# A change to a kernel

A Trainium2 kernel in raw Bass. Each change is traced through the code before it is run; then its result is given, and at the end why.

## The inputs

From the reference program:

~~~python
D_MODEL = 1024
BATCH = 1
SEQ = 512
DEPTH = 1
N_META = 16
D_SSD = D_MODEL
D_CONF = D_MODEL
D_MIX = D_SSD + D_CONF
SSD_HEADDIM = 64
SSD_HEADS = D_SSD // SSD_HEADDIM
SSD_GROUPS = 4
SSD_HPG = SSD_HEADS // SSD_GROUPS
SSD_STATE = 128
SSD_CONV = 4
SSD_CHUNK = 128
D_XBC = D_SSD + 2 * SSD_GROUPS * SSD_STATE
CONF_KERNEL = 31
D_IN = D_SSD + D_XBC + SSD_HEADS + 2 * D_CONF
PEER_HEADS = 8
PEER_NKEYS = 128
PEER_EXPERTS = PEER_NKEYS * PEER_NKEYS
PEER_DKEY = 256
PEER_TOPK = 16
PEER_BLOCK = 256
EPS = 1e-5
HEAD_DIM = 64
N_Q_HEADS = 8
N_KV_HEADS = 2
Q_REP = N_Q_HEADS // N_KV_HEADS
ATTN_WIDTH = N_Q_HEADS * HEAD_DIM
KV_WIDTH = N_KV_HEADS * HEAD_DIM
WINDOW = 128
ATTN_BLOCK = 128
N_GMLP_GROUPS = 8
GMLP_WIDTH = D_MODEL - ATTN_WIDTH
GMLP_GROUP_DIM = GMLP_WIDTH // N_GMLP_GROUPS
CHUNK = 128
MIX_WIDTH = ATTN_WIDTH + GMLP_WIDTH
IN_WIDTH = ATTN_WIDTH + 2 * KV_WIDTH + 2 * GMLP_WIDTH
N_EXPERTS = 32
TOP_K = 4
D_FF = D_MODEL
SWIGLU_LIMIT = 7.0
SWIGLU_ALPHA = 1.702
def setup_inputs(seed=0):
    out = dict(first_inputs(seed))
    for name, value in second_inputs(seed + 1).items():
        if name != "x":
            out[name + "_2"] = value
    return out
def setup_inputs(seed=0):
    import zlib
    import numpy as np
    out = dict(_drawn_inputs(seed))
    spreads = {}
    factors = {'ssd_conv_b': 2.778,
     'ssd_D': 10.657,
     'conf_conv_b': 3.146,
     'conf_ln_g': 2.779,
     'conf_ln_b': 5.152,
     'b_in_2': 3.62,
     'sinks_2': 49.815,
     'ln_v_g_2': 6.527,
     'ln_v_b_2': 24.121,
     'b_spatial_2': 4.153,
     'b_router_2': 4.347,
     'b_gate_2': 8.0,
     'b_up_2': 8.0,
     'b_down_2': 6.364,
     'ln2_b_2': 2.852,
     'ssd_norm_w': 2.751,
     'norm_ffn_w': 2.884,
     'b_out_2': 2.699}
    for name, (base, spread) in spreads.items():
        noise = np.random.default_rng([zlib.crc32(name.encode()), seed]).standard_normal(out[name].shape)
        drawn = base * np.exp(spread * noise) if base else spread * noise
        out[name] = __import__('jax').numpy.asarray(drawn.astype(out[name].dtype))
    for name, factor in factors.items():
        out[name] = (out[name] * factor).astype(out[name].dtype)
    return out
~~~

## The kernel

This version passes the check below. Parts that the changes do not touch are left out, as marked.

~~~python
from contextlib import ExitStack
import concourse.bass as bass
from concourse import mybir
F32 = mybir.dt.float32
F32R = mybir.dt.float32r
I32 = mybir.dt.int32
U32 = mybir.dt.uint32
BF16 = mybir.dt.bfloat16
ACT = mybir.ActivationFunctionType
ALU = mybir.AluOpType
AX = mybir.AxisListType
P = 128
D = 1024
KD = D // P
T = 512
M = T // P
META = 16
TA = T + META
HALF = TA // 2
EPS = 1e-5
D_XBC = 2048
HEADS = 16
GROUPS = 4
XT = KD
# ... lines 25 to 32 left out
def chained(eng, sem, start=0):
    n = [start]
    def step(ins):
        n[0] += 1
        ins.then_inc(sem, 1)
        eng.wait_ge(sem, n[0])
    return step
# ... lines 40 to 50 left out
    def sb(self, name, shape, dt=F32):
        return self.ctx.enter_context(self.nc.sbuf_tensor(f"{self.name}_{name}", shape, dt))
    def ps(self, name, shape, dt=F32):
        return self.ctx.enter_context(self.nc.psum_tensor(f"{self.name}_{name}", shape, dt))
    def sem(self, name):
        self.sems.append(self.nc.alloc_semaphore(f"{self.name}_{name}"))
        return self.sems[-1]
    def block(self):
        return self.nc.Block()
# ... lines 60 to 80 left out
def stage_norm_in(nc, c, a):
    with Stage(nc, "norm") as s:
# ... lines 83 to 86 left out
        root = s.sb("root", [P, M + 1])
# ... lines 88 to 91 left out
        cleared, squared, rooted, scaled = (s.sem(n) for n in ("cleared", "squared", "rooted", "scaled"))
        chain, turned, copied, high, low = (s.sem(n) for n in ("chain", "turned", "copied", "high", "low"))
        def part(i):
            m = (M, *range(M))[i // 2]
            n, at = (P, META + m * P) if m < M else (META, 0)
            return n, slice(4 * (i % 2), 4 * (i % 2) + 4), slice(at, at + n)
        with s.block() as block:
            @block.sync
            def _(sp):
                for m in range(M):
                    sp.dma_start(x[:, m, :], tokens(a["x"][0])[:, m, :]).then_inc(loaded[m], 16)
                sp.dma_start(x[0:META, M, :], a["meta_tokens"]).then_inc(loaded[M], 16)
                sp.dma_start(wn[:], a["norm_mix_w"]).then_inc(wn_in, 16)
            @block.scalar
            def _(act):
# ... lines 107 to 115 left out
                for i in range(2 * (M + 1)):
                    n, ks, cols = part(i)
# ... lines 118 to 120 left out
            def _(dve):
# ... lines 122 to 132 left out
                for i in range(2 * (M + 1) + 1):
# ... lines 134 to 140 left out
                    if i >= 1:
                        n, ks, cols = part(i - 1)
# ... lines 143 to 159 left out
def stage_project(nc, c, a):
# ... lines 161 to 174 left out
    with Stage(nc, "proj") as s:
# ... lines 176 to 198 left out
        ps = s.ps("ps", [P, 8, 512])
        w_in_sem = [s.sem(f"w_in{b}") for b in range(RING)]
        high, low, dt_high, dt_low = (s.sem(n) for n in ("high", "low", "dt_high", "dt_low"))
        consts_in = s.sem("consts_in")
        pair_done = s.sem("pair_done")
        sig, a_out, g_ready, conv_end, tapped, chain = (s.sem(n) for n in ("sig", "a_out", "g_ready", "conv_end", "tapped", "chain"))
# ... lines 205 to 219 left out
        with s.block() as block:
# ... lines 221 to 237 left out
            def _(pool):
                for b in range(4):
                    pool.memset(raw[:, b, 0:CONV - 1], 0.0).then_inc(zeroed, 1)
                pool.wait_ge(dt_high, 1)
                pool.tensor_tensor(wdt_lo[:], wdt[:], wdt_hi[:].bitcast(F32), ALU.subtract).then_inc(dt_low, 1)
            @block.tensor
            def _(pe):
                def project_dt():
                    pe.wait_ge(dt_low, 1)
                    pe.wait_ge(*released(DT_JOB - 4))
                    for m in range(M + 1):
                        n, at = (META, 0) if m == 0 else (P, META + (m - 1) * P)
# ... lines 250 to 279 left out
            def _(act):
# ... lines 281 to 286 left out
                def first_tap(i):
                    act.wait_ge(g_ready, i + 1)
                    act.activation(c.yT[:, KD + i, :], gated[:, i % 2, 0:T], ACT.Identity, scale=taps[:, i, 0:1],
                                   bias=cbias[:, i:i + 1])
# ... lines 291 to 296 left out
                for n in range(JOBS):
# ... lines 298 to 312 left out
                    elif kind == "x":
# ... lines 314 to 317 left out
                        act.activation(acc[:, i % 4, :], raw[:, i % 4, 0:TA], ACT.Identity, scale=xtaps[:, i, 0:1],
                                       bias=xbias[:, i:i + 1]).then_inc(raw_tap, 1)
                    elif kind == "z":
                        act.activation(c.zT[:, i, 0:HALF - META], pair(n)[:, 0, META:HALF], ACT.Silu)
                        act.activation(c.zT[:, i, HALF - META:T], pair(n)[:, 1, :], ACT.Silu).then_inc(z_out, 1)
# ... lines 323 to 336 left out
            def _(dve):
# ... lines 338 to 342 left out
                dve.wait_ge(consts_in, 96)
                def dt_start():
                    dve.wait_ge(dt_done, 1)
                    dtp = ps[:, 7, 0:16 * (M + 1)].rearrange("p (m h) -> p m h", m=M + 1)
                    bias = dtb[:].unsqueeze(1).to_broadcast([P, M, HEADS])
# ... lines 348 to 365 left out
                def low_part(n):
                    dve.wait_ge(high, n + 1)
                    dve.tensor_tensor(w_lo[:, n % RING, :, :], w[n % RING], w_hi[:, n % RING, :, :].bitcast(F32),
                                      ALU.subtract).then_inc(low, 1)
# ... lines 370 to 386 left out
                def long_conv(i, part):
# ... lines 388 to 391 left out
                    for k in range(2 + part * SEG, min(2 + part * SEG + SEG, CK)):
                        out = y if k % 2 == 0 else odd[:]
                        if k % 2 in sums:
                            dve.wait_ge(tapped, sums[k % 2])
# ... lines 396 to 398 left out
                        sums[k % 2] = taps_done[0]
# ... lines 400 to 406 left out
                taps_done, sums = [0], {}
                for n in range(RING):
                    low_part(n)
                for i in range(ROUNDS):
                    if i < LAST:
                        gate(i)
                    for part in range(ROUND):
# ... lines 414 to 421 left out
                            dt_start()
                        if i == 2 and part == 1:
                            dt_finish()
# ... lines 425 to 481 stand in the diff
        alog = s.sb("alog", [P, HEADS])
        dsk = s.sb("dsk", [P, KD])
        nw = s.sb("nw", [P, KD])
        acs = s.sb("acs", [P, CH, HEADS])
        keep = s.sb("keep", [P, CH, HEADS])
        dec = s.sb("dec", [P, CH, HEADS])
        xdt = s.sb("xdt", [P, HEADS, 64])
        xw = s.sb("xw", [P, HEADS, 64])
        btok = s.sb("btok", [P, GROUPS, P])
        state = s.sb("state", [P, HEADS, 64])
# ... lines 492 to 512 stand in the diff
            @block.sync
            def _(sp):
# ... lines 515 to 522 stand in the diff
                pe.matmul(A_[:, 128:128 + CH * HEADS], c.ones[:], dta, start=True, stop=True).then_inc(cs_done, 1)
                def turn(ch):
                    at, n = cols(ch)
                    if ch > 0:
                        pe.wait_ge(s_ok, ch)
                    for h in range(2):
                        for k in range(4):
                            t = pe.transpose(X[0:n, h, k * P:(k + 1) * P], c.xbcT[:, 4 * h + k, at:at + n], c.ident[:])
                        t.then_inc(x_turned, 1)
                    if ch == M:
                        return
                    pe.wait_ge(cs_ok, 1) if ch == 0 else pe.wait_ge(b_taken, ch)
                    for g in range(GROUPS):
                        t = pe.transpose(A_[0:n, g * P:(g + 1) * P], c.xbcT[:, XT + g, at:at + n], c.ident[:])
                    t.then_inc(b_turned, 1)
                def new_state(ch):
                    n = cols(ch)[1]
                    pe.wait_ge(xw_ok, ch + 1)
                    pe.wait_ge(b_taken, ch + 1)
                    for g in range(GROUPS):
                        mm = pe.matmul(X[:, g // 2, (g % 2) * 256:(g % 2) * 256 + 256], btok[0:n, g, :],
                                       xw[0:n, 4 * g:4 * g + 4, :].rearrange("p h d -> p (h d)"), start=True, stop=True)
                    mm.then_inc(st_done, 1)
                def decays(n):
# ... lines 547 to 555 stand in the diff
                    if n >= 1:
# ... lines 557 to 562 stand in the diff
                decays(0)
                for n in range(16):
                    ch, g = n // 4 + 1, n % 4
                    if n + 1 < 16:
                        decays(n + 1)
                    pe.wait_ge(w_ok, n + 1)
                    pe.wait_ge(xdt_ok, ch + 1)
                    pe.wait_ge(s_ok, ch)
                    if n >= 2:
                        pe.wait_ge(y_taken, n - 1)
                    for r in range(4):
                        h = 4 * g + r
                        out = Y[64 * (r % 2):64 * (r % 2) + 64, n % 2, (r // 2) * P:(r // 2) * P + P]
                        pe.matmul(out, xdt[:, h, :], lmat[:, n % 2, r, :], start=True, stop=False)
                        mm = pe.matmul(out, state[:, h, :], cw[:, n % 2, r, :], start=False, stop=True)
                    mm.then_inc(y_done, 1)
# ... lines 579 to 595 stand in the diff
                act.activation(dec[:], dec[:], ACT.Exp).then_inc(w_exp, 1)
                def take_b(ch):
                    n = cols(ch)[1]
# ... lines 599 to 604 stand in the diff
                    act.wait_ge(r_done, n + 1)
# ... lines 606 to 620 stand in the diff
                dve.wait_ge(aneg, 1)
                dve.scalar_tensor_tensor(out=c.dta[:], in0=c.dt[:], scalar=-1.0,
                                         in1=alog[:].unsqueeze(1).to_broadcast([P, CH, HEADS]),
                                         op0=ALU.mult, op1=ALU.mult).then_inc(dta_ok, 1)
                dve.wait_ge(cs_done, 1)
                n_ = CH * HEADS
                step(dve.tensor_copy(acs[:].rearrange("p c h -> p (c h)"), A_[:, 0:n_]))
                step(dve.tensor_copy(dec[:].rearrange("p c h -> p (c h)"), A_[:, 128:128 + n_]))
                dve.tensor_tensor(keep[:], dec[:], acs[:], ALU.subtract).then_inc(cs_ok, 2)
                dve.wait_ge(w_exp, 2)
                def take_x(ch):
                    n = cols(ch)[1]
                    for h in range(2):
                        dve.wait_ge(x_turned, 2 * ch + h + 1)
                        ins = dve.tensor_tensor(xdt[0:n, 8 * h:8 * h + 8, :],
                                                X[0:n, h, :].rearrange("p (h d) -> p h d", h=8),
# ... lines 637 to 639 left out
                    ins.then_inc(xdt_ok, 1)
                    dve.wait_ge(xdt_ok, ch + 1)
                    dve.tensor_tensor(xw[0:n, :, :], xdt[0:n, :, :],
                                      keep[0:n, ch, :].unsqueeze(2).to_broadcast([n, HEADS, 64]), ALU.mult).then_inc(xw_ok, 1)
                def take_state(ch):
                    dve.wait_ge(st_done, ch + 1)
                    new = X[:].rearrange("p b (h d) -> p (b h) d", d=64)
# ... lines 647 to 649 left out
                    step(dve.tensor_tensor(state[:], state[:], dec[:, ch, :].unsqueeze(2).to_broadcast([P, HEADS, 64]),
                                           ALU.mult))
                    dve.tensor_tensor(state[:], state[:], new, ALU.add).then_inc(s_ok, 1)
                def prepare(n):
                    ch, g = n // 4 + 1, n % 4
                    at, _ = cols(ch)
                    dve.wait_ge(r_done, n + 1)
                    if n >= 2:
# ... lines 658 to 674 stand in the diff
                prepare(0)
                for n in range(16):
                    ch, g = n // 4 + 1, n % 4
# ... lines 678 to 683 stand in the diff
                        ins = dve.scalar_tensor_tensor(out=c.yT[:, j, at - META:at - META + P],
                                                       in0=c.xbcT[:, j, at:at + P], scalar=dsk[:, j:j + 1],
                                                       in1=Y[:, n % 2, k * P:k * P + P], op0=ALU.mult, op1=ALU.add)
                    step(ins)
                    y = c.yT[:, 2 * g:2 * g + 2, at - META:at - META + P]
                    dve.tensor_tensor(y, y, c.zT[:, 2 * g:2 * g + 2, at - META:at - META + P],
                                      ALU.mult).then_inc(y_taken, 1)
# ... lines 691 to 704 stand in the diff
        w = s.sb("w", [P, RAW, 2, D])
        w_hi = s.sb("w_hi", [P, RING, 2, D], F32R)
        w_lo = s.sb("w_lo", [P, RING, 2, D], F32R)
        y_hi = s.sb("y_hi", [P, RING, 2, T], F32R)
        y_lo = s.sb("y_lo", [P, RING, 2, T], F32R)
        acc = s.ps("acc", [P, M, 2, 512])
        bb = s.sb("bb", [P, D]) if bias is not None else None
        loaded = [s.sem(f"loaded{b}") for b in range(RAW)]
        res_in, bias_in, used, done, y_high, w_high, y_low, w_low, chain = (s.sem(n) for n in (
            "res_in", "bias_in", "used", "done", "y_high", "w_high", "y_low", "w_low", "chain"))
        pairs = kt // 2
        with s.block() as block:
            @block.sync
            def _(sp):
                for q in range(pairs):
                    if q >= RAW:
                        sp.wait_ge(w_low, q - RAW + 1)
                    sp.dma_start(w[:, q % RAW, :, :], rows(w_dram)[:, 2 * q:2 * q + 2, :]).then_inc(loaded[q % RAW], 16)
                    if q == RAW - 1:
                        if resid is not None:
                            sp.dma_start(c.h[:], tokens(resid)).then_inc(res_in, 16)
                        if bias is not None:
                            sp.dma_start(bb[:], bias.to_broadcast([P, D])).then_inc(bias_in, 16)
            @block.scalar
            def _(act):
                for q in range(pairs):
                    if q >= RING:
                        act.wait_ge(used, q - RING + 1)
                    act.activation(y_hi[:, q % RING, :, :], yT[:, 2 * q:2 * q + 2, :], ACT.Copy).then_inc(y_high, 1)
                    act.wait_ge(loaded[q % RAW], 16 * (q // RAW + 1))
                    act.activation(w_hi[:, q % RING, :, :], w[:, q % RAW, :, :], ACT.Copy).then_inc(w_high, 1)
            @block.tensor
            def _(pe):
                for q in range(pairs):
# ... lines 739 to 741 left out
                    for m in range(M):
                        for n in range(2):
                            out, cols = acc[:, m, n, :], slice(n * 512, n * 512 + 512)
# ... lines 745 to 750 left out
                            if q == pairs - 1:
                                mm.then_inc(done, 1)
# ... lines 753 to 755 left out
            def _(dve):
                step = chained(dve, chain)
                for q in range(pairs):
                    r = q % RING
                    dve.wait_ge(y_high, q + 1)
                    dve.tensor_tensor(y_lo[:, r, :, :], yT[:, 2 * q:2 * q + 2, :], y_hi[:, r, :, :].bitcast(F32),
                                      ALU.subtract).then_inc(y_low, 1)
                    dve.wait_ge(w_high, q + 1)
                    dve.tensor_tensor(w_lo[:, r, :, :], w[:, q % RAW, :, :], w_hi[:, r, :, :].bitcast(F32),
                                      ALU.subtract).then_inc(w_low, 1)
# ... lines 766 to 769 left out
                for m in range(M):
                    for n in range(2):
                        dve.wait_ge(done, 2 * m + n + 1)
# ... lines 773 to 777 left out
def stage_token_norm(nc, c, a, name, dst, dstT=None, centre=False, norm=True, row_w=None, row_b=None, col_w=None,
                     save=None, first=None):
    src = c.h
    with Stage(nc, name) as s:
# ... lines 782 to 789 left out
        (w_in, summed, meaned, centred, squared, var, root, inv, scaled, turned, copied, saved, chain) = (
            s.sem(n) for n in ("w_in", "summed", "meaned", "centred", "squared", "var", "root", "inv", "scaled",
# ... lines 792 to 889 left out
def stage_queries(nc, c, a):
    with Stage(nc, "query") as s:
# ... lines 892 to 898 left out
        def cols(t, n):
            return t[:, :, (n % 4) * P:(n % 4) * P + P]
        with s.block() as block:
            @block.sync
            def _(sp):
                for n in range(NQ // 4):
                    if n >= 2:
                        sp.wait_ge(low, 4 * (n - 1))
                    sp.dma_start(w[:, n % 2, :, :], wq[:, :, n * 512:n * 512 + 512]).then_inc(w_in[n % 2], 16)
# ... lines 908 to 922 left out
            def _(dve):
                for n in range(NQ):
                    dve.wait_ge(high, n + 1)
                    dve.tensor_tensor(cols(w_lo, n), cols(w[:, n // 4 % 2, :, :], n), cols(w_hi, n).bitcast(F32),
                                      ALU.subtract).then_inc(low, 1)
            @block.tensor
            def _(pe):
                for n in range(NQ):
                    pe.wait_ge(low, n + 1)
                    if n >= 4:
                        pe.wait_ge(q_taken, n - 3)
                    for k in range(KD):
                        hi, lo = cols(w_hi, n)[:, k, :], cols(w_lo, n)[:, k, :]
                        pe.matmul(q_ps[:, n % 4, :], hi, c.x_hi[:, k, :], start=(k == 0), stop=False)
                        pe.matmul(q_ps[:, n % 4, :], hi, c.x_lo[:, k, :], start=False, stop=False)
                        mm = pe.matmul(q_ps[:, n % 4, :], lo, c.x_hi[:, k, :], start=False, stop=(k == KD - 1))
                    mm.then_inc(q_done, 1)
# ... lines 940 to 948 left out
        S = s.sb("S", [P, 2, NQ, NK])
# ... lines 950 to 968 left out
        (keys_in, s_done, s_taken, s_used, chain, centred, exped, picks, turned, copied) = (
            s.sem(n) for n in ("keys_in", "s_done", "s_taken", "s_used", "chain", "centred",
                               "exped", "picks", "turned", "copied"))
# ... lines 972 to 992 left out
            def _(pool):
                for t in range(SCORED):
                    pool.wait_ge(wd_h, t + 1)
                    pool.tensor_tensor(tile(wd_lo, t), tile(wd, t), tile(wd_hi, t).bitcast(F32),
                                       ALU.subtract).then_inc(wd_l, 1)
# ... lines 998 to 1136 left out
def stage_gate_matrix(nc, c, a):
    U = 4
    R = 4
# ... lines 1140 to 1143 left out
        ps = s.ps("ps", [P, R, U, NK])
        minus = s.sb("minus", [P, TD])
        far = s.sb("far", [P, 2, NK])
        (weighed, g_done, taken, negated, spread, tented) = (s.sem(n) for n in (
            "weighed", "g_done", "taken", "negated", "spread", "tented"))
# ... lines 1149 to 1177 left out
            def _(pool):
                with pool.Fori(0, BATCHES) as b:
                    for v in range(2):
                        pool.wait_ge(wd_h, b * 2 + (v + 1))
                        pool.wait_ge(gelued, b * 2 + (v + 1))
                        pool.tensor_tensor(wd_lo[:, v, :], wd[:, v, :], wd_hi[:, v, :].bitcast(F32),
                                           ALU.subtract).then_inc(wd_l, 1)
# ... lines 1185 to 1294 left out
def stage_peer_experts(nc, c, a):
    U = 8
# ... lines 1297 to 1313 left out
        Y = s.ps("Y", [P, 6, 512])
# ... lines 1315 to 1555 left out
            def _(act):
                for k in range(KD):
                    act.activation(c.x_hi[:, k, :], c.hT[:, k, :], ACT.Copy).then_inc(high, 1)
            @block.vector
            def _(dve):
                for k in range(KD):
                    dve.wait_ge(high, k + 1)
                    dve.tensor_tensor(c.x_lo[:, k, :], c.hT[:, k, :], c.x_hi[:, k, :].bitcast(F32),
                                      ALU.subtract).then_inc(low, 1)
AH = 8
AJ = 4
GG = 8
# ... lines 1568 to 1587 left out
        sq = s.sb("sq", [P, M, GG, 64])
        stat = s.sb("stat", [P, 2, M, GG])
        ps = s.ps("ps", [P, 8, 512])
# ... lines 1591 to 1733 left out
        S = s.ps("S", [P, 2, 2, 512])
        X = s.ps("X", [P, 2, 4, P])
# ... lines 1736 to 1745 left out
            def _(sp):
                sp.dma_start(sink[:], a["sinks_2"].to_broadcast([P, AH]).rearrange("p (t j) -> p t j", t=2)).then_inc(sink_in, 16)
                sp.dma_start(wsT[:], a["w_spatial_2T"]).then_inc(ws_in, 16)
                bs = a["b_spatial_2"][0].rearrange("(k two) t -> two k t", two=2)
                for two in range(2):
                    sp.dma_start(bsb[64 * two:64 * two + 64, :, :],
                                 bs[two:two + 1].to_broadcast([64, 4, P])).then_inc(bs_in, 16)
            @block.gpsimd
            def _(pool):
                pool.memset(mask[:], 0.0).then_inc(masked, 1)
                pool.wait_ge(masked, 1)
                pool.affine_select(out=mask[:, 0:P], in_=mask[:, 0:P], compare_op=ALU.is_gt, fill=NEG, base=0,
                                   pattern=[[1, P]], channel_multiplier=-1).then_inc(masked, 1)
                pool.affine_select(out=mask[:, P:W2], in_=mask[:, P:W2], compare_op=ALU.is_ge, fill=NEG, base=0,
                                   pattern=[[-1, P]], channel_multiplier=1).then_inc(masked, 1)
                pool.wait_ge(ws_in, 16)
                pool.affine_select(out=wsT[:], in_=wsT[:], compare_op=ALU.is_ge, fill=0.0, base=0,
                                   pattern=[[0, GG], [1, P]], channel_multiplier=-1).then_inc(ws_ok, 1)
# ... lines 1764 to 1887 left out
CHUNK = 512
# ... lines 1889 to 1905 left out
        tot = s.sb("tot", [P, M])
# ... lines 1907 to 1926 left out
        ps = s.ps("ps", [P, 8, 512])
# ... lines 1928 to 1936 left out
            def _(sp):
                sp.dma_start(wr[:], rows(a["w_router_2"][0])).then_inc(wr_in, 16)
                sp.dma_start(br[:], a["b_router_2"].to_broadcast([P, EXPERTS])).then_inc(br_in, 16)
                sp.dma_start(bd[:], a["b_down_2"][0]).then_inc(bd_in, 16)
                sp.wait_ge(blanked, 2)
                sp.dma_start(table.rearrange("(p r) w -> p r w", p=P), blank[:]).then_inc(blank_out, 16)
                sp.wait_ge(owned, 1)
                e = sp.value_load(c.owner[0:1, 0:1], min_val=0, max_val=EXPERTS - 1)
                for q in range(AHEAD):
                    sp.dma_start(c.raw[q], chunk_source(a, e, q)).then_inc(c.ahead[q], 16)
# ... lines 1947 to 1994 left out
            def _(act):
                act.wait_ge(shifted, 1)
                act.activation(gate[:], gate[:], ACT.Exp).then_inc(exped, 1)
                act.wait_ge(turned, 1)
                act.activation(geT[:], ps[0:EXPERTS, 3, :].rearrange("e (m t) -> e m t", m=M), ACT.Copy).then_inc(gt_ok, 1)
# ... lines 2000 to 2070 left out
def stage_experts(nc, c, a):
# ... lines 2072 to 2076 left out
    with Stage(nc, "moe") as s:
# ... lines 2078 to 2081 left out
        bias = s.sb("bias", [P, 2 * D], F32R)
# ... lines 2083 to 2095 left out
        Y = s.ps("Y", [P, 2, CHUNK])
        X = s.ps("X", [P, 2, 4, P])
# ... lines 2098 to 2117 left out
        with s.block() as block:
# ... lines 2119 to 2174 left out
            def _(pe):
# ... lines 2176 to 2189 left out
                with pe.Fori(0, NBLK // 2) as it:
                    for u in range(2):
                        j = it * 2 + u
                        with pe.If(j < n):
                            pe.wait_ge(x_low, j + 1)
                            pe.wait_ge(picked, j + 1)
                            for p in range(PIECES):
# ... lines 2197 to 2214 left out
                                else:
                                    for f in range(2):
# ... lines 2217 to 2219 left out
                                        for b in range(2):
                                            cols = slice(b * CHUNK, (b + 1) * CHUNK)
# ... lines 2222 to 2231 left out
            def _(act):
# ... lines 2233 to 2257 left out
                with act.Fori(0, NBLK // 2) as it:
                    for u in range(2):
                        j = it * 2 + u
                        with act.If(j < n):
# ... lines 2262 to 2278 left out
                            for b in range(2):
                                ins = act.activation(y[:, u, b * CHUNK:(b + 1) * CHUNK], Y[:, b, :], ACT.Copy,
                                                     scale=slot[:, u, 2:3].bitcast(F32))
# ... lines 2282 to 2346 left out
def stage_combine_norm(nc, c, a, out):
    with Stage(nc, "comb") as s:
# ... lines 2349 to 2353 left out
        rstd = s.sb("rstd", [P, M])
        loaded = [s.sem(f"loaded{m}") for m in range(M)]
        (gain_in, shift_in, chain, folded, ready, summed, centred, squared, var, root, scaled, finished, saved) = (
            s.sem(n) for n in ("gain_in", "shift_in", "chain", "folded", "ready", "summed", "centred", "squared",
                               "var", "root", "scaled", "finished", "saved"))
        src = c.pair_rows.rearrange("(m p k) d -> p m k d", p=P, k=EK)
        with s.block() as block:
            @block.sync
            def _(sp):
                for m in range(M):
                    sp.dma_start(r[:, m, :, :], src[:, m, :, :]).then_inc(loaded[m], 16)
                    if m == 0:
                        sp.dma_start(gain[:], a["ln2_g_2"].to_broadcast([P, D])).then_inc(gain_in, 16)
                        sp.dma_start(shift[:], a["ln2_b_2"].to_broadcast([P, D])).then_inc(shift_in, 16)
                for m in range(M):
                    sp.wait_ge(finished, m + 1)
                    sp.dma_start(tokens(out)[:, m, :], c.h[:, m, :]).then_inc(saved, 16)
                sp.wait_ge(saved, 16 * M)
# ... lines 2372 to 2385 left out
            def _(act):
                for m in range(M):
                    act.wait_ge(ready, m + 1)
                    act.activation(junk[:, 0, :], c.h[:, m, :], ACT.Copy, accum_out=mean[:, m:m + 1]).then_inc(summed, 1)
                    act.wait_ge(centred, m + 1)
                    act.activation(junk[:, 1, :], c.h[:, m, :], ACT.Square, accum_out=rstd[:, m:m + 1]).then_inc(squared, 1)
                    act.wait_ge(var, m + 1)
                    act.activation(rstd[:, m:m + 1], rstd[:, m:m + 1], ACT.Sqrt).then_inc(root, 1)
            @block.vector
            def _(dve):
# ... lines 2396 to 2403 left out
                def centre(m):
                    h = c.h[:, m, :]
                    dve.wait_ge(summed, m + 1)
                    step(dve.tensor_scalar(mean[:, m:m + 1], mean[:, m:m + 1], 1.0 / D, None, ALU.mult))
                    dve.tensor_scalar(h, h, mean[:, m:m + 1], None, ALU.subtract).then_inc(centred, 1)
                def scale(m):
                    h, v = c.h[:, m, :], rstd[:, m:m + 1]
                    dve.wait_ge(squared, m + 1)
                    dve.tensor_scalar(v, v, 1.0 / D, EPS, ALU.mult, ALU.add).then_inc(var, 1)
                    dve.wait_ge(root, m + 1)
                    step(dve.reciprocal(v, v))
                    dve.scalar_tensor_tensor(out=h, in0=h, scalar=v, in1=gain[:], op0=ALU.mult, op1=ALU.mult).then_inc(scaled, 1)
                dve.wait_ge(gain_in, 16)
                for m in range(M):
                    add_rows(m)
                    if m >= 1:
                        scale(m - 1)
                    centre(m)
                scale(M - 1)
def program(nc, a, out):
    with ExitStack() as ctx:
# ... lines 2425 to 2427 left out
        with ExitStack() as mixed:
            c.yT = c.sb(mixed, "yT", [P, 2 * KD, T])
            with ExitStack() as front:
                c.front(front)
                with ExitStack() as tmp:
                    c.u_hi = c.sb(tmp, "u_hi", [P, KD, TA], F32R)
# ... lines 2434 to 2440 stand in the diff
            c.peer(peer)
            with ExitStack() as tmp:
                xn = c.sb(tmp, "xn", [P, M, D])
# ... lines 2444 to 2456 left out
def second_block(nc, c, a, out):
    with ExitStack() as mix:
# ... lines 2459 to 2461 left out
        stage_out_proj(nc, c, a, "out2", c.mixT, a["w_out_2"], KD, None, ALPHA, bias=a["b_out_2"])
# ... lines 2463 to 2468 left out
class Common:
    def __init__(self, nc, ctx):
        self.nc = nc
        self.ident = self.sb(ctx, "ident", [P, P])
        self.ones = self.sb(ctx, "ones", [P, P])
        self.upper = self.sb(ctx, "upper", [P, P])
        self.count = self.sb(ctx, "count", [P, P])
        self.count_i = self.sb(ctx, "count_i", [P, P], I32)
    def sb(self, ctx, name, shape, dt=F32):
        return ctx.enter_context(self.nc.sbuf_tensor(f"all_{name}", shape, dt))
# ... lines 2479 to 2508 left out
        self.xbcT = self.sb(ctx, "xbcT", [P, 16, TA])
        self.zT = self.sb(ctx, "zT", [P, KD, T])
        self.dt = self.sb(ctx, "dt", [P, M + 1, HEADS])
        self.dta = self.sb(ctx, "dta", [P, M + 1, HEADS])
FRONT = ("x", "meta_tokens", "norm_mix_w", "w_in", "ssd_dt_bias", "conf_taps", "conf_conv_b", "ssd_taps",
         "ssd_conv_b", "ssd_A_log", "ssd_D", "ssd_norm_w", "conf_ln_g", "conf_ln_b")
def layout(inputs):
# ... lines 2516 to 2541 left out
    cols = np.concatenate([heads, np.arange(AH * 64, 1792)])
# ... lines 2543 to 2550 left out
    bias = np.stack([v["b_gate_2"][0], v["b_up_2"][0]], 1)
# ... lines 2552 to 2574 left out
~~~

## The check

Each version is built for the chip and then run in the instruction-level simulator with its race detector on. The run must end, and the outputs must be finite and agree with the reference within bounds. A version can fail by a data race, a semaphore race, a deadlock, NaN or inf, wrong values, a read of memory that it has not written, or a refusal by the build. The simulator fills memory that was never written with NaN and refuses most reads of bytes that still belong to an earlier tile. The race detector takes semaphore waits and drains, with what follows from them, as order. Queue order serves between TensorE's matmuls and transposes, except in the row-tile case below; on another engine it does not order a compute instruction's write after an earlier compute instruction's read, whatever the distance. It also counts as data races, when nothing orders them, two engines on one PSUM bank and 32-partition quadrant, reads included; two matmuls from different row tiles of one tiling mode into one bank and quadrant; and two Pool instructions in which different Q7 cores both read or both write the same 16 partitions, the cores being counted from each operand's start partition. A wait on an engine's compute instruction covers its earlier compute instructions. Most reads of SBUF or PSUM bytes last written under another tensor's name are refused, padding included.

## Change 1, to the kernel above

~~~diff
--- before.py
+++ after.py
@@ -425,57 +425,6 @@
                         if i >= 1 and part == 4:
                             short_convs(2 * i - 2)
                 short_convs(2 * ROUNDS - 2)
-def stage_conf_norm(nc, c, a):
-    with Stage(nc, "cnorm") as s:
-        sq = s.sb("sq", [P, KD, T])
-        rstd = s.sb("rstd", [P, T])
-        gam = s.sb("gam", [P, KD])
-        bet = s.sb("bet", [P, KD])
-        tot = s.ps("tot", [P, 2, T])
-        consts_in = s.sem("consts_in")
-        summed, centred, squared, var, root, chain, normed, done = (
-            s.sem(n) for n in ("summed", "centred", "squared", "var", "root", "chain", "normed", "done"))
-        with s.block() as block:
-            @block.sync
-            def _(sp):
-                sp.dma_start(gam[:], a["conf_ln_g"]).then_inc(consts_in, 16)
-                sp.dma_start(bet[:], a["conf_ln_b"]).then_inc(consts_in, 16)
-            @block.tensor
-            def _(pe):
-                for i in range(KD):
-                    mm = pe.matmul(tot[:, 0, :], c.ones[:], c.yT[:, KD + i, :], start=(i == 0), stop=(i == KD - 1))
-                mm.then_inc(summed, 1)
-                for i in range(KD):
-                    pe.wait_ge(squared, i + 1)
-                    mm = pe.matmul(tot[:, 1, :], c.ones[:], sq[:, i, :], start=(i == 0), stop=(i == KD - 1))
-                mm.then_inc(summed, 1)
-            @block.vector
-            def _(dve):
-                step = chained(dve, chain)
-                dve.wait_ge(summed, 1)
-                for i in range(KD):
-                    y = c.yT[:, KD + i, :]
-                    dve.scalar_tensor_tensor(out=y, in0=tot[:, 0, :], scalar=-1.0 / D, in1=y,
-                                             op0=ALU.mult, op1=ALU.add).then_inc(centred, 1)
-                dve.wait_ge(summed, 2)
-                dve.tensor_scalar(rstd[:], tot[:, 1, :], 1.0 / D, EPS, ALU.mult, ALU.add).then_inc(var, 1)
-                dve.wait_ge(root, 1)
-                step(dve.reciprocal(rstd[:], rstd[:]))
-                for i in range(KD):
-                    y = c.yT[:, KD + i, :]
-                    dve.tensor_tensor(y, y, rstd[:], ALU.mult).then_inc(normed, 1)
-            @block.scalar
-            def _(act):
-                for i in range(KD):
-                    act.wait_ge(centred, i + 1)
-                    act.activation(sq[:, i, :], c.yT[:, KD + i, :], ACT.Square).then_inc(squared, 1)
-                act.wait_ge(var, 1)
-                act.activation(rstd[:], rstd[:], ACT.Sqrt).then_inc(root, 1)
-                act.wait_ge(consts_in, 32)
-                for i in range(KD):
-                    act.wait_ge(normed, i + 1)
-                    y = c.yT[:, KD + i, :]
-                    act.activation(y, y, ACT.Silu, scale=gam[:, i:i + 1], bias=bet[:, i:i + 1]).then_inc(done, 1)
 def stage_ssd(nc, c, a):
     CH = M + 1
     with Stage(nc, "ssd") as s:
@@ -492,21 +441,32 @@
         lmat = s.sb("lmat", [P, 2, 4, P])
         cw = s.sb("cw", [P, 2, 4, P])
         cbm = s.sb("cbm", [P, 2, P])
-        sq = s.sb("sq", [P, KD, T])
-        rstd = s.sb("rstd", [P, GROUPS, T])
+        sq = s.sb("sq", [P, 4, 2, P])
+        rstd = s.sb("rstd", [P, M * GROUPS])
+        gam = s.sb("gam", [P, KD])
+        bet = s.sb("bet", [P, KD])
+        csq = s.sb("csq", [P, KD, T])
+        crstd = s.sb("crstd", [P, M])
         X = s.ps("X", [P, 2, 512])
         A_ = s.ps("A", [P, 512])
         R = s.ps("R", [P, 2, 4, P])
         CB = s.ps("CB", [P, 4, P])
-        Y = s.ps("Y", [P, 2, 512])
+        Y = s.ps("Y", [P, 2, 256])
+        tot = s.ps("tot", [P, 512])
         consts_in = s.sem("consts_in")
         aneg, dta_ok, cs_done, cs_ok, w_exp, chain, dve_w = (
             s.sem(n) for n in ("aneg", "dta_ok", "cs_done", "cs_ok", "w_exp", "chain", "dve_w"))
         x_turned, b_turned, b_taken, xdt_ok, xw_ok = (
             s.sem(n) for n in ("x_turned", "b_turned", "b_taken", "xdt_ok", "xw_ok"))
-        r_done, e_ok, e_exp, q_exp, w_ok = (s.sem(n) for n in ("r_done", "e_ok", "e_exp", "q_exp", "w_ok"))
+        r_done, r_read, e_exp, q_exp, w_ok = (s.sem(n) for n in ("r_done", "r_read", "e_exp", "q_exp", "w_ok"))
         y_done, y_taken, st_done, s_ok = (s.sem(n) for n in ("y_done", "y_taken", "st_done", "s_ok"))
-        squared, sums, var, root = (s.sem(n) for n in ("squared", "sums", "var", "root"))
+        squared, sums, var, root, inv, spread, normed = (
+            s.sem(n) for n in ("squared", "sums", "var", "root", "inv", "spread", "normed"))
+        c_sum, c_centred, c_squared, c_sq_sum, c_var, c_root, c_inv, c_spread, c_normed, c_done = (
+            s.sem(n) for n in ("c_sum", "c_centred", "c_squared", "c_sq_sum", "c_var", "c_root", "c_inv", "c_spread",
+                               "c_normed", "c_done"))
+        c_sums, y_sums = CB[:, 2, 0:M], CB[:, 3, 0:M * GROUPS]
+        wide = [X[:, 0, :], X[:, 1, :], *(R[:, i, :, :].rearrange("p r t -> p (r t)") for i in range(2))]
         def cols(ch):
             return (0, META) if ch == 0 else (META + (ch - 1) * P, P)
         with s.block() as block:
@@ -515,8 +475,13 @@
                 sp.dma_start(alog[:], a["ssd_A_log"].to_broadcast([P, HEADS])).then_inc(consts_in, 16)
                 sp.dma_start(dsk[:], a["ssd_D"]).then_inc(consts_in, 16)
                 sp.dma_start(nw[:], a["ssd_norm_w"]).then_inc(consts_in, 16)
+                sp.dma_start(gam[:], a["conf_ln_g"]).then_inc(consts_in, 16)
+                sp.dma_start(bet[:], a["conf_ln_b"]).then_inc(consts_in, 16)
             @block.tensor
             def _(pe):
+                for i in range(KD):
+                    mm = pe.matmul(tot[:], c.ones[:], c.yT[:, KD + i, :], start=(i == 0), stop=(i == KD - 1))
+                mm.then_inc(c_sum, 1)
                 pe.wait_ge(dta_ok, 1)
                 dta = c.dta[:].rearrange("p c h -> p (c h)")
                 pe.matmul(A_[:, 0:CH * HEADS], c.upper[:], dta, start=True, stop=True)
@@ -547,9 +512,7 @@
                     ch, g = n // 4 + 1, n % 4
                     at, _ = cols(ch)
                     if n >= 2:
-                        pe.wait_ge(e_ok, n - 1)
-                        pe.wait_ge(q_exp, n - 1)
-                        pe.wait_ge(w_ok, n - 1)
+                        pe.wait_ge(r_read, n - 1)
                     for r in range(4):
                         pe.matmul(R[:, n % 2, r, :], c.dta[:, ch, 4 * g + r:4 * g + r + 1].to_broadcast([P, P]),
                                   c.upper[:], start=True, stop=True)
@@ -557,6 +520,23 @@
                         pe.wait_ge(dve_w, n)
                     pe.matmul(CB[:, n % 2, :], c.xbcT[:, XT + g, at:at + P], c.xbcT[:, XT + 4 + g, at:at + P],
                               start=True, stop=True).then_inc(r_done, 1)
+                def square_sums(n):
+                    pe.wait_ge(squared, n + 1)
+                    for k in range(2):
+                        mm = pe.matmul(y_sums[:, n:n + 1], sq[:, n % 4, k, :], c.ones[:, 0:1], start=(k == 0), stop=(k == 1))
+                    mm.then_inc(sums, 1)
+                def conf_square_sums(m):
+                    pe.wait_ge(c_squared, KD)
+                    for i in range(KD):
+                        mm = pe.matmul(c_sums[:, m:m + 1], csq[:, i, m * P:m * P + P], c.ones[:, 0:1],
+                                       start=(i == 0), stop=(i == KD - 1))
+                    mm.then_inc(c_sq_sum, 1)
+                def conf_spread():
+                    pe.wait_ge(c_inv, 1)
+                    for m in range(M):
+                        mm = pe.matmul(tot[:, m * P:m * P + P], crstd[:, m:m + 1].to_broadcast([P, P]), c.ident[:],
+                                       start=True, stop=True)
+                    mm.then_inc(c_spread, 1)
                 turn(0)
                 new_state(0)
                 turn(1)
@@ -579,17 +559,25 @@
                     if g == 3 and ch < M:
                         new_state(ch)
                         turn(ch + 1)
+                    if n >= 3:
+                        square_sums(n - 3)
+                    if 5 <= n < 5 + M:
+                        conf_square_sums(n - 5)
+                    if n == 11:
+                        conf_spread()
+                for n in range(13, 16):
+                    square_sums(n)
+                pe.wait_ge(inv, 1)
+                pe.wait_ge(e_exp, 16)
                 for g in range(GROUPS):
-                    pe.wait_ge(squared, g + 1)
-                    pe.wait_ge(y_taken, 16)
-                    if g >= 2:
-                        pe.wait_ge(var, g - 1)
-                    for k in range(2):
-                        mm = pe.matmul(Y[:, g % 2, :], c.ones[:], sq[:, 2 * g + k, :], start=(k == 0), stop=(k == 1))
-                    mm.then_inc(sums, 1)
+                    for m in range(M):
+                        n = GROUPS * m + g
+                        mm = pe.matmul(wide[g][:, m * P:m * P + P], rstd[:, n:n + 1].to_broadcast([P, P]), c.ident[:],
+                                       start=True, stop=True)
+                    mm.then_inc(spread, 1)
             @block.scalar
             def _(act):
-                act.wait_ge(consts_in, 48)
+                act.wait_ge(consts_in, 80)
                 act.activation(alog[:], alog[:], ACT.Exp).then_inc(aneg, 1)
                 act.wait_ge(cs_ok, 2)
                 act.activation(keep[:], keep[:], ACT.Exp).then_inc(w_exp, 1)
@@ -599,6 +587,16 @@
                     act.wait_ge(b_turned, ch + 1)
                     act.activation(btok[0:n, :, :], A_[0:n, :].rearrange("p (g n) -> p g n", g=GROUPS),
                                    ACT.Copy).then_inc(b_taken, 1)
+                def square(n):
+                    ch, g = n // 4 + 1, n % 4
+                    at = (ch - 1) * P
+                    act.wait_ge(y_taken, n + 1)
+                    if n >= 4:
+                        act.wait_ge(sums, n - 3)
+                    act.activation(sq[:, n % 4, :, :], c.yT[:, 2 * g:2 * g + 2, at:at + P], ACT.Square).then_inc(squared, 1)
+                def conf_square(i):
+                    act.wait_ge(c_centred, i + 1)
+                    act.activation(csq[:, i, :], c.yT[:, KD + i, :], ACT.Square).then_inc(c_squared, 1)
                 take_b(0)
                 take_b(1)
                 for n in range(16):
@@ -606,15 +604,31 @@
                     if n >= 2:
                         act.wait_ge(y_done, n - 1)
                     act.activation(cw[:, n % 2, :, :], R[:, n % 2, :, :], ACT.Exp).then_inc(q_exp, 1)
-                    act.wait_ge(e_ok, n + 1)
-                    act.activation(lmat[:, n % 2, :, :], lmat[:, n % 2, :, :], ACT.Exp).then_inc(e_exp, 1)
+                    ch, g = n // 4 + 1, n % 4
+                    for r in range(4):
+                        h = 4 * g + r
+                        ins = act.activation(lmat[:, n % 2, r, :], R[:, n % 2, r, :], ACT.Relu, scale=-1.0, bias=acs[:, ch, h:h + 1])
+                    ins.then_inc(r_read, 1)
+                    act.wait_ge(r_read, n + 1)
+                    act.activation(lmat[:, n % 2, :, :], lmat[:, n % 2, :, :], ACT.Exp, scale=-1.0).then_inc(e_exp, 1)
                     if n % 4 == 0 and 1 < n // 4 + 1 < M:
                         take_b(n // 4 + 1)
-                for g in range(GROUPS):
-                    act.wait_ge(y_taken, 16)
-                    act.activation(sq[:, 2 * g:2 * g + 2, :], c.yT[:, 2 * g:2 * g + 2, :], ACT.Square).then_inc(squared, 1)
-                act.wait_ge(var, GROUPS)
+                    if n >= 2:
+                        square(n - 2)
+                    if 1 <= n < 5:
+                        conf_square(2 * n - 2)
+                        conf_square(2 * n - 1)
+                    if n == 9:
+                        act.wait_ge(c_var, 1)
+                        act.activation(crstd[:], crstd[:], ACT.Sqrt).then_inc(c_root, 1)
+                square(14)
+                square(15)
+                act.wait_ge(var, 1)
                 act.activation(rstd[:], rstd[:], ACT.Sqrt).then_inc(root, 1)
+                for i in range(KD):
+                    act.wait_ge(c_normed, i + 1)
+                    y = c.yT[:, KD + i, :]
+                    act.activation(y, y, ACT.Silu, scale=gam[:, i:i + 1], bias=bet[:, i:i + 1]).then_inc(c_done, 1)
             @block.vector
             def _(dve):
                 step = chained(dve, chain)
@@ -658,17 +672,34 @@
                         dve.wait_ge(y_done, n - 1)
                     dve.tensor_tensor(cbm[:, n % 2, :], CB[:, n % 2, :], c.upper[:], ALU.mult).then_inc(dve_w, 1)
                     dve.wait_ge(q_exp, n + 1)
-                    for r in range(4):
-                        h = 4 * g + r
-                        ins = dve.tensor_scalar(lmat[:, n % 2, r, :], R[:, n % 2, r, :], acs[:, ch, h:h + 1], 0.0,
-                                                ALU.subtract, ALU.min)
-                    ins.then_inc(e_ok, 1)
                     dve.tensor_tensor(cw[:, n % 2, :, :], cw[:, n % 2, :, :],
                                       c.xbcT[:, XT + 4 + g, at:at + P].unsqueeze(1).to_broadcast([P, 4, P]), ALU.mult)
                     dve.wait_ge(e_exp, n + 1)
                     dve.wait_ge(dve_w, n + 1)
                     dve.tensor_tensor(lmat[:, n % 2, :, :], lmat[:, n % 2, :, :],
                                       cbm[:, n % 2, :].unsqueeze(1).to_broadcast([P, 4, P]), ALU.mult).then_inc(w_ok, 1)
+                def conf_centre(i):
+                    y = c.yT[:, KD + i, :]
+                    dve.wait_ge(c_sum, 1)
+                    dve.scalar_tensor_tensor(out=y, in0=tot[:], scalar=-1.0 / D, in1=y,
+                                             op0=ALU.mult, op1=ALU.add).then_inc(c_centred, 1)
+                def conf_scale(i):
+                    y = c.yT[:, KD + i, :]
+                    dve.wait_ge(c_spread, 1)
+                    dve.tensor_tensor(y, y, tot[:], ALU.mult).then_inc(c_normed, 1)
+                def conf_work(n):
+                    if n < 4:
+                        conf_centre(2 * n)
+                        conf_centre(2 * n + 1)
+                    if n == 9:
+                        dve.wait_ge(c_sq_sum, M)
+                        dve.tensor_scalar(crstd[:], c_sums, 1.0 / D, EPS, ALU.mult, ALU.add).then_inc(c_var, 1)
+                    if n == 11:
+                        dve.wait_ge(c_root, 1)
+                        dve.reciprocal(crstd[:], crstd[:]).then_inc(c_inv, 1)
+                    if n >= 12:
+                        conf_scale(2 * n - 24)
+                        conf_scale(2 * n - 23)
                 take_x(0)
                 take_state(0)
                 take_x(1)
@@ -678,6 +709,7 @@
                     at, _ = cols(ch)
                     if n + 1 < 16:
                         prepare(n + 1)
+                    conf_work(n)
                     dve.wait_ge(y_done, n + 1)
                     for k in range(2):
                         j = 2 * g + k
@@ -691,14 +723,14 @@
                     if g == 3 and ch < M:
                         take_state(ch)
                         take_x(ch + 1)
-                for g in range(GROUPS):
-                    dve.wait_ge(sums, g + 1)
-                    dve.tensor_scalar(rstd[:, g, :], Y[:, g % 2, :], 1.0 / 256, EPS, ALU.mult, ALU.add).then_inc(var, 1)
+                dve.wait_ge(sums, 16)
+                dve.tensor_scalar(rstd[:], y_sums, 1.0 / 256, EPS, ALU.mult, ALU.add).then_inc(var, 1)
                 dve.wait_ge(root, 1)
-                step(dve.reciprocal(rstd[:], rstd[:]))
+                dve.reciprocal(rstd[:], rstd[:]).then_inc(inv, 1)
                 for j in range(KD):
+                    dve.wait_ge(spread, j // 2 + 1)
                     dve.scalar_tensor_tensor(out=c.yT[:, j, :], in0=c.yT[:, j, :], scalar=nw[:, j:j + 1],
-                                             in1=rstd[:, j // 2, :], op0=ALU.mult, op1=ALU.mult).then_inc(chain, 1)
+                                             in1=wide[j // 2], op0=ALU.mult, op1=ALU.mult).then_inc(normed, 1)
 def stage_out_proj(nc, c, a, name, yT, w_dram, kt, resid, resid_scale, bias=None):
     RAW, RING = 4, 3
     with Stage(nc, name) as s:
@@ -2434,7 +2466,6 @@
                     c.u_lo = c.sb(tmp, "u_lo", [P, KD, TA], F32R)
                     stage_norm_in(nc, c, a)
                     stage_project(nc, c, a)
-                stage_conf_norm(nc, c, a)
                 stage_ssd(nc, c, a)
             stage_out_proj(nc, c, a, "out1", c.yT, a["w_out"][0], 2 * KD, a["x"][0], 1.0)
         with ExitStack() as peer:
~~~

### Trace

1. Hunks in order.
- `stage_conf_norm` is removed with its semaphores and its `tot`, and its call in `program` goes too.
- `stage_ssd` buffers: `sq` becomes [P,4,2,P], `rstd` [P,16], and `gam`, `bet`, `csq`, `crstd` are new. `Y` shrinks from [P,2,512] to [P,2,256], and a new PSUM `tot` [P,512] is added.
- Semaphores: `e_ok` becomes `r_read`, and `inv`, `spread`, `normed` and ten `c_*` are new. `c_sums` is CB[:,2,0:4], `y_sums` is CB[:,3,0:16], and `wide` views X and R.
- SP: two more loads on `consts_in`.
- TensorE: column sums into `tot`; `decays` waits on `r_read` alone; `square_sums`, `conf_square_sums`, `conf_spread` and a spreading tail are added.
- ScalarE: Relu out of R, then Exp with scale -1; `square`, `conf_square`, the `crstd` root at n == 9, and a Silu tail.
- VectorE: the clamp out of R is removed; `conf_work(n)` goes in after `prepare(n + 1)`; new tail.

2. Space. SBUF: the old `sq` (16384 B) and `rstd` (8192 B) go. The new `sq` (4096), `csq` (16384) and under 200 B more come to less, so the stage shrinks.
PSUM: X 4096 B, A 2048, R 4096, CB 2048, Y 2048, tot 2048 make 16384 B, exactly the eight banks. Y therefore holds both its slots in one bank, where before each slot of 512 fp32 had its own.

3. Constants: `consts_in` gets five DMAs, 80, and `act.wait_ge(consts_in, 80)` needs all of them. VectorE reaches `dsk` and `nw` through `aneg`. The count closes.

4. Is the Relu form still the old clamp? Old: min(R - acs, 0), then Exp. New: Relu(-R + acs) = -min(R - acs, 0), then Exp with scale -1. The values are equal. `acs` is written before `cs_ok` reaches 2, which ScalarE awaits. For slot reuse, `act.wait_ge(y_done, n - 1)` precedes the rewrite of `lmat[:, n % 2]`. R is now read by ScalarE only, and `r_read` fires on the last of the four Relus, after the `q_exp` read, so `pe.wait_ge(r_read, n - 1)` covers both reads of that R bank.

5. Does the one-bank Y keep TensorE and VectorE apart? The write goes to `Y[64 * (r % 2):..., n % 2, ...]`, guarded by `if n >= 2: pe.wait_ge(y_taken, n - 1)`. The read is `in1=Y[:, n % 2, k * P:k * P + P]` after `dve.wait_ge(y_done, n + 1)`.
- n = 0: TensorE fills Y[:,0] and `y_done` becomes 1.
- n = 1: `decays(2)` needs `r_read` 1 and `dve_w` 2. Then come `w_ok` 2, `xdt_ok` 2 and `s_ok` 1, with no `y_taken` wait at all. Y[:,1] is written.
- VectorE at n = 0 runs `prepare(1)`, which gives `dve_w` 2 and `w_ok` 2, then `conf_work(0)`, and only then waits for `y_done` 1 and reads Y[:,0].
Every wait TensorE makes before writing Y[:,1] is met by VectorE instructions issued before the Y[:,0] read. The read waits only for `y_done` 1, raised before the Y[:,1] write. Neither is ordered after the other.

6. Do the two accesses share bank and quadrants? The write covers partitions 0-63 and 64-127 over r; the read covers all 128. Both slots lie in the same 2 KiB. The PSUM page of the Trainium skill says that a different address in the same bank and quadrant still collides. A middle trip, n = 6: writing Y[:,0] waits `y_taken` 5, which covers the read of n = 4; the read of n = 5 in the same bank remains free. The guard was of the right distance for two banks and is one short for one bank. This is a data race, first met at TensorE's trip 1.

7. Are the sums in the CB bank safe? In trip n TensorE issues `decays(n + 1)`, then the y matmuls, then `square_sums(n - 3)`. At n = 3, `square_sums(0)` writes CB[:,3,0] after `squared` 1, which ScalarE raises at its trip 2. VectorE's `prepare(4)` reads CB[:,0] after `r_done` 5 and `y_done` 3. TensorE has no wait on `dve_w` 5 before `square_sums(0)`. This is another unordered pair on one bank, and `conf_square_sums` at n = 5 to 8 behaves the same way.

8. Does `conf_work` fit ScalarE's waits? Trip 1: `conf_square(0)` and `(1)` wait on `c_centred` 1 and 2, from `conf_work(0)`, which follows `prepare(1)`; that needs `e_exp` 2, raised earlier in the same ScalarE trip. Trip 4: `c_centred` 8 from `conf_work(3)`, after `prepare(4)` and `e_exp` 5; this closes too. TensorE's `c_squared` 8 at n = 5 follows.
At ScalarE n == 9, `act.wait_ge(c_var, 1)` needs `conf_work(9)`, which stands after `prepare(10)`. `prepare(10)` holds `dve.wait_ge(q_exp, 11)`, and the eleventh `q_exp` comes from ScalarE trip 10. ScalarE waits in trip 9 for VectorE, and VectorE waits for ScalarE trip 10. That is a cycle on every schedule.

9. Remaining places. The `sq` ring of four: `square(n)` waits `sums` n - 3, so the slot's last reader is done. `tot`: the spread waits `c_inv`, which comes from VectorE after all its centring reads of `tot`. `wide` at the tail: R's last reads are covered by `e_exp` 16, and VectorE's reads of X precede `inv`. `crstd` passes by `c_var`, `c_root`, `c_inv`, each waited on. The broadcast stationary operand has the form that `c.dta` already uses in `decays`, with `c.ident` as moving operand; K is 128 and the output 128 wide, legal for TensorE into PSUM.

10. Weighing. There are three faults: the Y bank shared by TensorE's write and VectorE's read, from trip 1; the CB bank, from trip 3; and the ScalarE/VectorE cycle at trip 9. The cycle is certain. The Y race also exists on every schedule, since no semaphore chain orders the pair, and its accesses come many trips before the cycle closes. A detector that takes waits as order should meet it first; a report made only at the end would show the hang instead. The forecast is a data race on the Y bank, with a deadlock as the alternative.

Verdict before the run: it fails with a data race (chance of passing: 2 in 100).

### Result

The version failed with a data race.

~~~text
PsumBankConflict: PSUM bank conflict (core 0): PE WRITE(ssd_Y) and the earlier DVE READ(ssd_Y) both use PSUM bank 6, partitions 0-31, and nothing orders them: the earlier instruction is DVE instruction #373 and engine PE is only synchronized with DVE instructions through #369.
Prior Instruction I-4288 : DVE TensorScalarPtr out=[dt.float32@all_yT_set+512:[[8192, 128], [1, 128]]] in=[dt.float32@all_xbcT_set+544:[[8448, 128], [1, 128]], dt.float32@ssd_dsk_set+1:[[8, 128], [1, 1]], dt.float32@ssd_Y_set+128:[[512, 128], [1, 128]]] op0=AluOpType.mult reverse0=False op1=AluOpType.add reverse1=False apply_transpose=False is_tensor_scalar_addr=False is_scalar_tensor_tensor=True is_tensor_tensor_scan=False negate_second_output=False  update:S[ssd_chain]++1
Current Instruction I-3575 :  PE Matmult wait:S[ssd_s_ok]>=1 out=[dt.float32@ssd_Y_set+256:[[512, 64], [1, 128]]] in=[dt.float32@ssd_lmat_set+512:[[1024, 128], [1, 128]], dt.float32@ssd_xdt_set+256:[[1024, 128], [1, 64]]] start_tensor_calc=True stop_tensor_calc=False tile_size=(128, 64) tile_position=(0, 0) 
~~~

## Trying a fix

Steps 5 and 6 found this fault. PE instruction I-3575 writes ssd_Y+256, slot 1 of bank 6, knowing DVE only through #369; DVE #373 (I-4288) reads slot 0 at ssd_Y+128. One bank needs `y_taken` n. Steps 7 and 8 name two more faults, mended too.

~~~diff
--- before.py
+++ after.py
@@ -466,5 +466,5 @@
             s.sem(n) for n in ("c_sum", "c_centred", "c_squared", "c_sq_sum", "c_var", "c_root", "c_inv", "c_spread",
                                "c_normed", "c_done"))
-        c_sums, y_sums = CB[:, 2, 0:M], CB[:, 3, 0:M * GROUPS]
+        c_sums, y_sums = tot[:, 0:M], CB[:, 3, 0:M * GROUPS]
         wide = [X[:, 0, :], X[:, 1, :], *(R[:, i, :, :].rearrange("p r t -> p (r t)") for i in range(2))]
         def cols(ch):
@@ -523,4 +523,5 @@
                 def square_sums(n):
                     pe.wait_ge(squared, n + 1)
+                    pe.wait_ge(dve_w, min(n + 5, 16))
                     for k in range(2):
                         mm = pe.matmul(y_sums[:, n:n + 1], sq[:, n % 4, k, :], c.ones[:, 0:1], start=(k == 0), stop=(k == 1))
@@ -549,6 +550,6 @@
                     pe.wait_ge(xdt_ok, ch + 1)
                     pe.wait_ge(s_ok, ch)
-                    if n >= 2:
-                        pe.wait_ge(y_taken, n - 1)
+                    if n >= 1:
+                        pe.wait_ge(y_taken, n)
                     for r in range(4):
                         h = 4 * g + r
@@ -619,5 +620,5 @@
                         conf_square(2 * n - 2)
                         conf_square(2 * n - 1)
-                    if n == 9:
+                    if n == 10:
                         act.wait_ge(c_var, 1)
                         act.activation(crstd[:], crstd[:], ACT.Sqrt).then_inc(c_root, 1)
~~~

`y_taken` n follows the Y read of trip n - 1. In trip n, `square_sums(n - 3)` awaits `dve_w` n + 2, capped at 16, past the newest CB read. `c_sums` in `tot` lies between the centring reads and the spread, ordered by `c_squared` and `c_inv`. ScalarE awaits `c_var` after its eleventh `e_exp`, so `prepare(10)` can finish. The added waits close no cycle on paper; a hidden fault in the left-out lines or the one-column matmuls remains possible. Chance of passing: 86 in 100.

The patched version passed the check.

The run confirms that the four hunks together pass; no run tested one alone, and the patched version was not run on a chip. The patch cures the Y fault and keeps the one-bank Y. It gives up the overlap of TensorE's Y writes with VectorE's Y reads of the trip before, and `y_taken` n also waits for the `c.zT` multiply, which reads no Y. The printed lines show no further place to mend.

## Why change 1 failed

The deciding rule, from the check's text and the PSUM page of the Trainium skill, is that two engines on one bank and quadrant need an order, whatever the address. The kernel before the change had the same `y_taken` wait, protected by `Y = s.ps("Y", [P, 2, 512])`, one bank per slot. A chip could be harmed too: the page measures such overlaps as `PSUM_COLLISION` with wrong reads. Overlap in time here is not run.

The trace in hindsight. The forecast was right. Steps 5 and 6 decided it.

Step 4's "R is now read by ScalarE only" is false: in the tail VectorE reads R through `wide[j // 2]` for j = 4 to 7. Step 5's "Every wait TensorE makes" being met by VectorE is false for `r_read` 1, which ScalarE raises; that gives no order after the Y read either. Step 1's "`decays` waits on `r_read` alone" is also false: it still waits on `dve_w`, as step 5 itself uses.

Step 7's pair at n = 3 is falsely called unordered, and so is step 10's "from trip 3". Before `square_sums(0)`, `turn(2)` waits for `s_ok` 2, which VectorE raises in `take_state(1)`, after the CB read of `prepare(4)`. The first CB pair without an order is at n = 4, `square_sums(1)` against the read of `prepare(5)`. Of the trips 5 to 8 that step 7 names for `conf_square_sums`, n = 7 is likewise ordered, by `s_ok` 3 in `turn(3)`; the others are not.

The first result settles which fault is met first. The CB pairs from n = 4 on and the cycle of step 8 follow from the code, but no run showed either. Step 7 also leaves out a pair on the CB bank that the cycle keeps from being reached: VectorE's read of `c_sums` in `conf_work(9)` against TensorE's `square_sums(6)`. The patched version has none of these: `pe.wait_ge(dve_w, min(n + 5, 16))` orders the `cbm` reads, `c_sums` lies in `tot`, and `if n == 10:` breaks the cycle.

To carry over. When a change shrinks a double-buffered PSUM tile so that both slots share a 2 KiB bank, recheck every reuse wait by bank and quadrant: a guard that lets the other engine still be reading the neighbouring slot is one trip short.
